# Layer-0 MLP sums kept unscaled until the last group, and a reordered final norm and output store

A Trainium2 kernel in raw Bass, reviewed for correctness before it was run.

## The reference

~~~python
import math
import jax, jax.numpy as jnp
from jax import lax
import numpy as np
D_MODEL = 1024
BATCH = 1
SEQ = 512
DEPTH = 2
N_A_LAYERS = DEPTH // 2
N_B_LAYERS = DEPTH - N_A_LAYERS
LRU_WIDTH = D_MODEL
LRU_BLOCKS = 8
LRU_BLOCK_W = LRU_WIDTH // LRU_BLOCKS
CONV_W = 4
LRU_C = 8.0
N_HEADS = 8
HEAD_DIM = D_MODEL // N_HEADS // 2
V_DIM = 2 * HEAD_DIM
QK_WIDTH = N_HEADS * 2 * HEAD_DIM
V_WIDTH = N_HEADS * V_DIM
D_FF = 4 * D_MODEL
Q_BLOCK = 128
NORM_EPS = 1e-6
SUBLN_EPS = 1e-5
kernel_name = "hawk_yoco_diff_attention_trunk"
def rmsnorm(x, g, eps=NORM_EPS):
    x32 = x.astype(jnp.float32)
    y = x32 * lax.rsqrt(jnp.mean(x32 * x32, axis=-1, keepdims=True) + eps)
    return (y * g.astype(jnp.float32)).astype(x.dtype)
def alibi_slopes(n_heads):
    return jnp.asarray(np.array([2.0 ** (-8.0 * (h + 1) / n_heads) for h in range(n_heads)], dtype=np.float32))
def sq_relu_mlp(h, w1, w2):
    u = jax.nn.relu(h @ w1)
    return (u * u) @ w2
def _lru_combine(c1, c2):
    a1, b1 = c1
    a2, b2 = c2
    return a1 * a2, a2 * b1 + b2
def recurrent_block(h, w_in, b_in, conv_w, conv_b, gate_w, gate_b, lam, w_out):
    B, S, _ = h.shape
    xy = h @ w_in + b_in
    xb, yb = jnp.split(xy, 2, axis=-1)
    gate = jax.nn.gelu(yb)
    xc = lax.conv_general_dilated(
        xb, conv_w[:, None, :], window_strides=(1,), padding=((CONV_W - 1, 0),),
        dimension_numbers=('NWC', 'WIO', 'NWC'), feature_group_count=LRU_WIDTH) + conv_b
    x32 = xc.astype(jnp.float32)
    xg = x32.reshape(B, S, LRU_BLOCKS, LRU_BLOCK_W)
    g = jnp.einsum('bsnc,gncd->gbsnd', xg, gate_w.astype(jnp.float32)).reshape(2, B, S, LRU_WIDTH)
    g = g + gate_b.astype(jnp.float32)[:, None, None, :]
    r = jax.nn.sigmoid(g[0])
    i = jax.nn.sigmoid(g[1])
    log_a = -LRU_C * r * jax.nn.softplus(-lam.astype(jnp.float32))
    a = jnp.exp(log_a)
    bx = jnp.sqrt(-jnp.expm1(2.0 * log_a)) * (i * x32)
    _, hs = lax.associative_scan(_lru_combine, (a, bx), axis=1)
    return (hs.astype(h.dtype) * gate) @ w_out
def diff_attention(h, w_q, lam_vecs, subln_g, w_o, k, v, slopes, lam_init):
    B, S, _ = h.shape
    nb = S // Q_BLOCK
    q = (h @ w_q).reshape(B, nb, Q_BLOCK, N_HEADS, 2, HEAD_DIM).transpose(1, 0, 2, 3, 4, 5)
    lv = lam_vecs.astype(jnp.float32)
    lam = jnp.exp(jnp.sum(lv[0] * lv[1])) - jnp.exp(jnp.sum(lv[2] * lv[3])) + lam_init
    scale = HEAD_DIM ** -0.5
    key_pos = jnp.arange(S)
    def block(args):
        qb, bi = args
        q_pos = bi * Q_BLOCK + jnp.arange(Q_BLOCK)
        rel = q_pos[:, None] - key_pos[None, :]
        bias = jnp.where(rel[None] >= 0, -slopes[:, None, None] * rel[None].astype(jnp.float32), -jnp.inf)
        s = jnp.einsum('bqhcd,bkhcd->bhcqk', qb, k).astype(jnp.float32) * scale
        p = jax.nn.softmax(s + bias[None, :, None], axis=-1)
        w = p[:, :, 0] - lam * p[:, :, 1]
        return jnp.einsum('bhqk,bkhe->bqhe', w.astype(v.dtype), v)
    o = lax.map(block, (q, jnp.arange(nb)))
    o = o.transpose(1, 0, 2, 3, 4).reshape(B, S, N_HEADS, V_DIM)
    o = rmsnorm(o, subln_g, SUBLN_EPS) * (1.0 - lam_init)
    return o.reshape(B, S, V_WIDTH) @ w_o
def setup_inputs(seed: int = 0) -> dict:
    key = jax.random.key(seed)
    ks = jax.random.split(key, 24)
    f32 = jnp.float32
    nA, nB = N_A_LAYERS, N_B_LAYERS
    res_scale = (2.0 * DEPTH) ** -0.5
    def nrm(k, shape, fan_in, extra=1.0):
        return jax.random.normal(k, shape, f32) * (fan_in ** -0.5) * extra
    def gain(k, shape):
        return 1.0 + 0.02 * jax.random.normal(k, shape, f32)
    a0 = jax.random.uniform(ks[0], (nA, LRU_WIDTH), f32, 0.9, 0.999)
    s0 = a0 ** (1.0 / LRU_C)
    a_lambda = jnp.log(s0) - jnp.log1p(-s0)
    return {
        "x": jax.random.normal(ks[1], (BATCH, SEQ, D_MODEL), f32),
        "a_norm": gain(ks[2], (nA, D_MODEL)),
        "a_w_in": nrm(ks[3], (nA, D_MODEL, 2 * LRU_WIDTH), D_MODEL),
        "a_b_in": 0.01 * jax.random.normal(ks[4], (nA, 2 * LRU_WIDTH), f32),
        "a_conv_w": nrm(ks[5], (nA, CONV_W, LRU_WIDTH), CONV_W),
        "a_conv_b": 0.01 * jax.random.normal(ks[6], (nA, LRU_WIDTH), f32),
        "a_gate_w": nrm(ks[7], (nA, 2, LRU_BLOCKS, LRU_BLOCK_W, LRU_BLOCK_W), LRU_BLOCK_W),
        "a_gate_b": 0.01 * jax.random.normal(ks[8], (nA, 2, LRU_WIDTH), f32),
        "a_lambda": a_lambda,
        "a_w_out": nrm(ks[9], (nA, LRU_WIDTH, D_MODEL), LRU_WIDTH, res_scale),
        "kv_norm": gain(ks[10], (D_MODEL,)),
        "w_kv": nrm(ks[11], (D_MODEL, QK_WIDTH + V_WIDTH), D_MODEL),
        "b_norm": gain(ks[12], (nB, D_MODEL)),
        "b_w_q": nrm(ks[13], (nB, D_MODEL, QK_WIDTH), D_MODEL),
        "b_lam": 0.1 * jax.random.normal(ks[14], (nB, 4, HEAD_DIM), f32),
        "b_subln": gain(ks[15], (nB, V_DIM)),
        "b_w_o": nrm(ks[16], (nB, V_WIDTH, D_MODEL), V_WIDTH, res_scale),
        "mlp_norm": gain(ks[17], (DEPTH, D_MODEL)),
        "mlp_w1": nrm(ks[18], (DEPTH, D_MODEL, D_FF), D_MODEL),
        "mlp_w2": nrm(ks[19], (DEPTH, D_FF, D_MODEL), D_FF, res_scale),
        "final_norm": gain(ks[20], (D_MODEL,)),
    }
def reference(x, a_norm, a_w_in, a_b_in, a_conv_w, a_conv_b, a_gate_w, a_gate_b, a_lambda, a_w_out,
              kv_norm, w_kv, b_norm, b_w_q, b_lam, b_subln, b_w_o,
              mlp_norm, mlp_w1, mlp_w2, final_norm):
    B, S, _ = x.shape
    slopes = alibi_slopes(N_HEADS)
    k = None
    v = None
    for l in range(DEPTH):
        if l < N_A_LAYERS:
            x = x + recurrent_block(rmsnorm(x, a_norm[l]), a_w_in[l], a_b_in[l], a_conv_w[l], a_conv_b[l],
                                    a_gate_w[l], a_gate_b[l], a_lambda[l], a_w_out[l])
        else:
            j = l - N_A_LAYERS
            lam_init = 0.8 - 0.6 * math.exp(-0.3 * l)
            x = x + diff_attention(rmsnorm(x, b_norm[j]), b_w_q[j], b_lam[j], b_subln[j], b_w_o[j],
                                   k, v, slopes, lam_init)
        x = x + sq_relu_mlp(rmsnorm(x, mlp_norm[l]), mlp_w1[l], mlp_w2[l])
        if l == N_A_LAYERS - 1:
            kv = rmsnorm(x, kv_norm) @ w_kv
            k = kv[..., :QK_WIDTH].reshape(B, S, N_HEADS, 2, HEAD_DIM)
            v = kv[..., QK_WIDTH:].reshape(B, S, N_HEADS, V_DIM)
    return rmsnorm(x, final_norm)
_drawn_inputs = setup_inputs
def setup_inputs(seed=0):
    import zlib
    import numpy as np
    out = dict(_drawn_inputs(seed))
    spreads = {}
    factors = {'a_norm': 8.0,
     'a_b_in': 3.252,
     'a_conv_b': 3.303,
     'a_gate_b': 8.0,
     'kv_norm': 26.019,
     'b_norm': 25.632,
     'b_subln': 64.0,
     'mlp_norm': 10.268,
     'final_norm': 8.734,
     'b_lam': 4.408}
    for name, (base, spread) in spreads.items():
        noise = np.random.default_rng([zlib.crc32(name.encode()), seed]).standard_normal(out[name].shape)
        drawn = base * np.exp(spread * noise) if base else spread * noise
        out[name] = __import__('jax').numpy.asarray(drawn.astype(out[name].dtype))
    for name, factor in factors.items():
        out[name] = (out[name] * factor).astype(out[name].dtype)
    return out
~~~

## The kernel before

This version passed the check below.

Parts that the change does not touch are left out, as marked.

~~~python
import math
from contextlib import ExitStack
import numpy as np
import concourse.bass as bass
from concourse import mybir
P = 128
D = 1024
S = 512
NCH = D // P
HEADS = 8
HEAD_DIM = D // HEADS // 2
V_DIM = 2 * HEAD_DIM
D_FF = 4 * D
GROUPS = D_FF // D
CONV_W = 4
PAD = CONV_W - 1
TILE = NCH * P
QB = S // P
NORM_EPS = 1e-6
SUBLN_EPS = 1e-5
LRU_C = 8.0
LAM_INIT = 0.8 - 0.6 * math.exp(-0.3)
GELU_C = math.sqrt(2.0 / math.pi)
GELU_CUBIC = 0.044715
SLOPE_0 = 2.0 ** (-8.0 / HEADS)
MASKED = 3.0e38
IN_ORDER = ("x0", "x1", "x2", "x3", "x4", "y0", "x5", "y1", "x6", "y2", "x7", "y3", "y4", "y5", "y6", "y7")
XT = [IN_ORDER.index(f"x{m}") for m in range(NCH)]
YT = [IN_ORDER.index(f"y{m}") for m in range(NCH)]
T_OUT = len(IN_ORDER)
NOP = 7
HALF = S // 2
PAIRS = NCH // 2
NPROD = 7
H11, H21, H22, T1, T2, T3, T4 = range(NOP)
BANKS_UP = ((0, 1), (2, 3), (6, 7))
UP = ((H11, 0, True), (T1, 1, True), (T2, 0, False), (H21, 2, True), (T3, 0, False), (H22, 1, False),
      (T4, 0, False))
DOWN = ((0, 0), (1, 1), (0, 1), (0, 1), (1, 1), (0, 0), (1, 0))
FRESH = (0, 1, 5)
FIRST_SUM = (0, 1, 2, 6)
BANKS_SUM = ((4, 5), (6, 7))
SLOTS = 4
PER = 4 * NPROD
T_MLP0 = T_OUT + NCH
T_V = T_MLP0 + PER * GROUPS
T_QK = T_V + NCH
T_O = T_QK + 2 * HEADS
T_MLP1 = T_O + NCH
TILES = T_MLP1 + PER * GROUPS
SOURCES = (None, ("q2", 0, 1, 0), ("q2", 0, 1, 1), None, ("q1", 0, 1, 0), ("q2", 0, 2, 0), None,
           ("q1", 1, 1, 0), ("q1", 1, 1, 2), ("q1", 1, 2, 0), None, ("q2", 1, 3, 0), None, ("q1", 1, 3, 0))
SUMS = {"q1": 3, "q2": 3}
R_PER = 10
R_MLP0 = T_MLP0
R_V = R_MLP0 + R_PER * GROUPS
R_MLP1 = R_V + T_MLP1 - T_V
B_MLP0 = T_MLP0
B_KV = B_MLP0
B_V = B_KV + NCH
SHIFT = T_V - B_V
# ... lines 62 to 73 left out
RING_TILES = [t for t in range(TILES) if quarter_of(t) is None]
assert len(RING_TILES) == R_MLP1 + R_PER * GROUPS
RING_OF = {t: r for r, t in enumerate(RING_TILES)}
HALVES = (slice(0, S), slice(S, D))
A11, A12, A21, A22, B12, B11, B22, B21 = range(0, 16, 2)
W_PER = 2 * NCH
W_MLP = (T_MLP0, T_MLP0 + W_PER * GROUPS + T_MLP1 - T_V)
def stored_tile(layer, g, place):
    return W_MLP[layer] + W_PER * g + place
KV_ORDER = (4, 5, 6, 7, 0, 1, 2, 3)
O_A = 0
O_Y = O_A + NCH
O_M0 = O_Y + NCH
O_U0 = O_M0 + 3 * PAIRS
O_KV = O_U0 + NOP * GROUPS
O_Q = O_KV + NCH
O_ATT = O_Q + NCH
# ... lines 91 to 97 left out
COLS = {}
# ... lines 99 to 104 left out
NCOLS = _at
BANK_COLS, BANK_STATS = 6, 7
BANK_GATES = ((4, 5), (6, 7))
BANK_SCORES, BANK_T, BANK_O = 2, 6, 7
BANKS_TURN = (4, 5)
RING = 4
WARM_UP = 2
RAWS = 2
OPEN = 3
OPEN_ATT = 4
def build(nc, x_t, weights, gate_weights, vectors, lam_vecs, final_gain, out):
    F32 = mybir.dt.float32
    F32R = mybir.dt.float32r
    ACT = mybir.ActivationFunctionType
    ALU = mybir.AluOpType
    keep = ExitStack()
    with keep:
        def sb(name, shape, dt, stack=keep):
            return stack.enter_context(nc.sbuf_tensor(name, shape, dt))
        def sem(name):
            return keep.enter_context(nc.semaphore(name))
# ... lines 126 to 210 left out
        ps = keep.enter_context(nc.psum_tensor("ps", [P, 8, S], F32))
# ... lines 212 to 267 left out
        quarter_in = {q: [sem(f"{q}_in{n}") for n in range(2)] for q in ("q1", "q2")}
        sum_in = {q: [sem(f"{q}_sum_in{n}") for n in range(2)] for q in ("q1", "q2")}
        quarter_added = sem("quarter_added")
        x_raw_done = sem("x_raw_done")
        x_sum_done = sem("x_sum_done")
        up_copied = sem("up_copied")
        up_added = sem("up_added")
        relu_done = sem("relu_done")
        squared = sem("squared")
        a_sum_done = sem("a_sum_done")
        scale_done = sem("scale_done")
        y_read = sem("y_read")
        turned = sem("turned")
        turned_read = sem("turned_read")
        gain_in = sem("gain_in")
        rows_mm = sem("rows_mm")
        row_squares = sem("row_squares")
        row_sum = sem("row_sum")
        row_ln = sem("row_ln")
        row_guess = sem("row_guess")
        row_rstd = sem("row_rstd")
        gained = sem("gained")
        out_dve = sem("out_dve")
        out_act = sem("out_act")
        stored = sem("stored")
        act_own = sem("act_own")
        dve_own = sem("dve_own")
# ... lines 295 to 306 left out
        QUARTERS = {"q1": q1, "q2": q2}
# ... lines 308 to 311 left out
        def quarter_adds(layer, g, n, half):
            return 4 * (layer * GROUPS + g) + 2 * n + half + 1
        def sums_read(layer, g, i):
            return NPROD * (layer * GROUPS + g) + i + 1
        block = keep.enter_context(nc.Block())
        @block.sync
        def _(sp):
            def load_half(t, n):
                ks = slice(n * TILE // 2, (n + 1) * TILE // 2)
                sp.dma_start(w_raw[:, t, ks], weights[t][:, ks]).then_inc(half_in[2 * t + n], 16)
            def load_x(m):
                sp.dma_start(x[:, m, :], x_t[m]).then_inc(x_in[m], 16)
            load_x(0)
            load_half(0, 0)
# ... lines 326 to 331 left out
            def load_ring(r, tile):
                sp.wait_ge(wlo_done, RING_TILES[r - RAWS] + 1)
                sp.dma_start(w_raw[:, r % RAWS, :], weights[tile]).then_inc(raw_in[r % RAWS], 16)
            def load_group(layer, g):
                r = (R_MLP0, R_MLP1)[layer] + R_PER * g
# ... lines 337 to 340 left out
                for half in range(2):
                    sp.wait_ge(quarter_added, quarter_adds(layer, g, 0, half))
                    load_ring(r + 2 + half, stored_tile(layer, g, A12 + half))
                two(r + 4, A22)
                two(r + 6, B22)
                two(r + 8, B21)
            for r in range(RAWS, R_MLP0):
                load_ring(r, r)
            for g in range(GROUPS):
                load_group(0, g)
            for r in range(R_V, R_MLP1):
                load_ring(r, W_MLP[1] - R_MLP1 + r)
            for g in range(GROUPS):
                load_group(1, g)
            sp.wait_ge(tile_done, down_tile(1, GROUPS - 1, 0))
            sp.dma_start(gain_rows[:, :], final_gain).then_inc(gain_in, 16)
            for n, tok in enumerate((0, 1, 2, 3)):
                for half, done in ((1, out_act), (0, out_dve)):
                    sp.wait_ge(done, n + 1)
                    sp.dma_start(out[tok][:, HALVES[half]], y[:, tok, HALVES[half]]).then_inc(stored, 16)
            sp.wait_ge(stored, 16 * QB * 2)
        @block.gpsimd
        def _(pool):
            own = Own(pool, pool_own)
            own.step(nc.gpsimd.memset(ones[:, :], 1.0))
            own.step(nc.gpsimd.memset(three_halves[:, :], 1.5))
            own.step(nc.gpsimd.memset(eps_col[:, :], NORM_EPS))
            own.wait()
            nc.gpsimd.memset(cols[:, 0, 0:1], 0.0).then_inc(consts_done, 1)
            pool.wait_ge(vec_in, 16)
            taps = [vec[:, COLS["conv_w"] + j * NCH:COLS["conv_w"] + (j + 1) * NCH] for j in range(CONV_W)]
            b_x = vec[:, COLS["b_in"]:COLS["b_in"] + NCH]
            for j in range(PAD):
                own.step(nc.gpsimd.tensor_scalar(pad[:, :, j:j + 1].rearrange("p m o -> p (m o)"), b_x, -1.0, 0.0, ALU.mult, ALU.add))
            own.step(nc.gpsimd.tensor_tensor(conv_c[:, :], taps[0], taps[1], ALU.add))
            for j in range(2, CONV_W):
                own.wait()
                own.step(nc.gpsimd.tensor_tensor(conv_c[:, :], conv_c[:, :], taps[j], ALU.add))
            own.wait()
            own.step(nc.gpsimd.tensor_tensor(conv_c[:, :], conv_c[:, :], b_x, ALU.mult))
# ... lines 381 to 384 left out
            def accumulate(n, layer):
                for m in range(2, NCH):
                    pool.wait_ge(sq_done, n * NCH + m + 1)
                    if m > 3 or layer:
                        pool.wait_ge(squares_in[m % 2], 16 * ((PAIRS - 1) * layer + m // 2 - 1))
                    nc.gpsimd.dma_start((acc, rstd)[m % 2][:, :], work[:, m % 4, :],
                                        accum_op=ALU.add).then_inc(squares_in[m % 2], 16)
            def add_quarter(layer, g, q, place, split=None, loaded=None, added=None):
                for half in range(2):
                    if loaded is not None:
                        pool.wait_ge(quarter_in[q][half], quarter_loads(layer, g, loaded))
                    if split is not None:
                        pool.wait_ge(wlo_done, split + half + 1)
                    if added is not None:
                        pool.wait_ge(quarter_added, quarter_adds(layer, g, added, half))
                    nc.gpsimd.dma_start(QUARTERS[q][:, half, :], weights[stored_tile(layer, g, place + half)],
                                        accum_op=ALU.add).then_inc(sum_in[q][half], 16)
            def load_quarter(layer, g, q, place, split):
                for half in range(2):
                    if split is not None:
                        pool.wait_ge(wlo_done, split + half + 1)
                    else:
                        pool.wait_ge(tile_done, (T_OUT, T_O)[layer])
                    nc.gpsimd.dma_start(QUARTERS[q][:, half, :],
                                        weights[stored_tile(layer, g, place + half)]).then_inc(quarter_in[q][half], 16)
# ... lines 410 to 426 left out
            def constants():
# ... lines 428 to 431 left out
                nc.gpsimd.affine_select(out=ident[:, :], in_=ident[:, :], compare_op=ALU.not_equal,
                                        fill=1.0, base=0, pattern=[[-1, P]],
                                        channel_multiplier=1).then_inc(consts_done, 1)
                own.step(nc.gpsimd.affine_select(out=bias[:, :], in_=bias[:, :], compare_op=ALU.is_ge,
                                                 fill=MASKED, base=S - P, pattern=[[-1, S]],
                                                 channel_multiplier=1))
                own.wait()
                nc.gpsimd.tensor_scalar(bias[:, :], bias[:, :], SLOPE_0, 0.0, ALU.mult,
                                        ALU.add).then_inc(consts_done, 1)
            add_others(0, 0)
            constants()
            for g in range(1, GROUPS):
                add_first(0, g)
                add_others(0, g)
            add_first(1, 0)
            accumulate(N_M1, 1)
            add_others(1, 0)
            for g in range(1, GROUPS):
                add_first(1, g)
                add_others(1, g)
            pool.wait_ge(gain_in, 16)
            for tok in range(QB):
                pool.wait_ge(row_squares, tok + 1)
                nc.gpsimd.tensor_tensor(y[:, tok, HALVES[1]], y[:, tok, HALVES[1]],
                                        gain_rows[:, HALVES[1]], ALU.mult).then_inc(gained, 1)
        @block.scalar
        def _(act):
            own = Own(act, act_own)
            def split_hi(t):
                if t >= TILES:
                    return
                quarter = quarter_of(t)
                if quarter is None:
                    r = RING_OF[t]
                    act.wait_ge(raw_in[r % RAWS], 16 * (r // RAWS))
                    src = w_raw[:, r % RAWS, :]
                else:
# ... lines 469 to 475 left out
                if t >= RING:
                    act.wait_ge(tile_done, t - RING + 1)
                nc.scalar.activation(w_hi[:, t % RING, :], src, ACT.Copy).then_inc(whi_done, 1)
            def operand_hi(dst, m, gain):
                nc.scalar.activation(dst[:, m, :], x[:, m, :], ACT.Copy,
                                     scale=gain).then_inc(ohi_done, 1)
            def square(layer, m):
                if m >= 6:
# ... lines 484 to 490 left out
            def take_log(g, psum, k):
                nc.scalar.activation(g, psum, ACT.Ln, scale=1.0 / D, bias=eps_col[:, 0:1]).then_inc(ln_done, 1)
            def take_root(g, k):
                act.wait_ge(ln_done, k + 1)
                nc.scalar.activation(g, g, ACT.Exp, scale=-0.5).then_inc(guess_done, 1)
            def norm_guess(n):
                act.wait_ge(stats_done, n + 1)
# ... lines 498 to 509 left out
            def half_hi(t, n):
                ks = slice(n * TILE // 2, (n + 1) * TILE // 2)
                act.wait_ge(half_in[2 * t + n], 16)
                nc.scalar.activation(w_hi[:, t, ks], w_raw[:, t, ks],
                                     ACT.Copy).then_inc(whi_done if n else first_hi, 1)
            def first_hi_of(m):
                act.wait_ge(x_in[m], 16)
# ... lines 517 to 535 left out
            act.wait_ge(decay_done, 1)
            nc.scalar.activation(small[:, 1, :], small[:, 0, :], ACT.Exp, scale=-1.0).then_inc(decay_done, 1)
            for m in range(4, NCH):
                first_square(m)
# ... lines 540 to 552 left out
            def tanh(m):
                act.wait_ge(gates_act, m + 1)
                act.wait_ge(ix_done, m + 1)
                nc.scalar.activation(lru_v[:, m, :], lru_r[:, m, :], ACT.Tanh,
                                     scale=small[:, 8, m:m + 1]).then_inc(tanh_done, 1)
            def decay_exp(m):
                act.wait_ge(tanh_done, m + 1)
                nc.scalar.activation(lru_r[:, m, :], lru_r[:, m, :], ACT.Exp,
                                     scale=small[:, 9, m:m + 1]).then_inc(lru_exp, 1)
            def root(m):
                act.wait_ge(lru_q, m + 1)
                nc.scalar.activation(lru_v[:, m, :], lru_v[:, m, :], ACT.Sqrt,
                                     scale=-1.0).then_inc(sqrt_done, 1)
                nc.scalar.activation(lru_r[:, m, :], lru_r[:, m, :], ACT.Copy, scale=-1.0,
                                     bias=1.0).then_inc(lru_a, 1)
# ... lines 568 to 571 left out
            def gated_hi(c):
                act.wait_ge(hs_done, c + 1)
                nc.scalar.activation(out_hi[:, c, :], lru_v[:, c, :], ACT.Copy).then_inc(ohi_done, 1)
            act.wait_ge(consts_done, 1)
            split_hi(4)
# ... lines 577 to 651 left out
            def residual_step(layer, t, b, n, gains):
                raw = x_raw[layer]
                def sums_hi(j):
                    act.wait_ge(x_sum_done, layer * PAIRS + j + 1)
                    nc.scalar.activation(x_hi[:, T1:, j, :], x_sum[layer][:, j % 3, :, :],
                                         ACT.Copy).then_inc(ohi_done, 1)
                for m in range(NCH):
                    j = m // 2
# ... lines 660 to 662 left out
                    nc.scalar.activation(raw[:, m, :, :].rearrange("p n s -> p (n s)"), x[:, m, :], ACT.Copy,
                                         scale=col(gains[0], gains[1] + m)).then_inc(x_raw_done, 1)
                    if m % 2 == 0:
                        if j:
                            sums_hi(j - 1)
                        act.wait_ge(x_raw_done, layer * NCH + m + 1)
                        nc.scalar.activation(x_hi[:, H11, j, :], raw[:, m, 0, :], ACT.Copy).then_inc(ohi_done, 1)
                    else:
                        act.wait_ge(x_raw_done, layer * NCH + m + 1)
                        nc.scalar.activation(x_hi[:, H21:H22 + 1, j, :], raw[:, m, :, :],
                                             ACT.Copy).then_inc(ohi_done, 1)
                    if m == NCH - 1:
                        split_hi(t + m + RING)
# ... lines 676 to 680 left out
            def copied(layer, g, n):
                i, to, pair, last = ((0, r11, 0, 4), (1, r22, 1, 6), (2, r12, 0, 4))[n]
                act.wait_ge(tile_done, up_tile(layer, g, 2 * i + 1) + 1)
                if g:
                    act.wait_ge(olo_done, o_act(layer, g - 1, last) + 1)
                elif layer:
                    act.wait_ge(olo_done, o_x(layer, n + 1, T1) + 1)
                nc.scalar.activation(to[:, :], up_banks(pair), ACT.Copy).then_inc(up_copied, 1)
            def activated(layer, g, n):
                group = layer * GROUPS + g
# ... lines 691 to 694 left out
                else:
                    act.wait_ge(tile_done, down_tile(layer, g, 0))
                    if g:
                        act.wait_ge(olo_done, o_act(layer, g - 1, 5) + 1)
                ins = nc.scalar.activation(to, src, ACT.Relu, scale=sign).then_inc(relu_done, 1)
                act.wait_ge(relu_done, 4 * group + n + 1)
                nc.scalar.activation(to, to, ACT.Square).then_inc(squared, 1)
            def act_hi(layer, g, i):
                group = layer * GROUPS + g
# ... lines 704 to 706 left out
                    act.wait_ge(a_sum_done, 4 * group + i)
                elif i == 0:
                    act.wait_ge(squared, 4 * group + 1)
                    if g == 0:
                        act.wait_ge(olo_done, (O_U0, O_U1)[layer])
                else:
                    act.wait_ge(squared, 4 * group + 4)
                if k >= SLOTS:
                    gg, ii = divmod(k - SLOTS, NOP)
                    act.wait_ge(tile_done, down_tile(gg // GROUPS, gg % GROUPS, 2 * ii + 1) + 1)
                nc.scalar.activation(a_hi[:, k % SLOTS, :, :].rearrange("p n s -> p (n s)"), src,
                                     ACT.Copy).then_inc(ohi_done, 1)
            def turned_rows(n):
                for f in (2 * n, 2 * n + 1):
                    act.wait_ge(turned, NCH + f + 1)
                    if f == 0:
                        act.wait_ge(olo_done, O_U1)
                    tok, half = divmod(f, 2)
                    nc.scalar.activation(y[:, tok, HALVES[half]], ps[:, BANKS_TURN[f % 2], :],
                                         ACT.Copy).then_inc(turned_read, 1)
            def mlp(layer, g, between=None):
                for s in range(PER):
                    if s in (2, 4, 6):
                        copied(layer, g, s // 2 - 1)
                    if s == 14:
                        activated(layer, g, 3)
                    if s or g:
                        split_hi(up_tile(layer, g, s + RING - 1))
                    if (g, s) == (0, 4):
                        norm_guess((N_M0, N_M1)[layer])
                    if (layer, g) == (1, 0) and s in (2, 4, 6, 8):
                        turned_rows(s // 2 - 1)
                    if s in (8, 10, 12):
                        activated(layer, g, s // 2 - 4)
                    for i, at in enumerate((9, 13, 14, 15, 19, 20, 21)):
                        if s == at:
                            act_hi(layer, g, i)
                    if between is not None:
                        between(s)
            def kv_operand(i):
                act.wait_ge(bank_read, B_KV + i + 1)
                operand_hi(h_hi, KV_ORDER[i], col("kv_norm", KV_ORDER[i]))
            def kv_early(s):
# ... lines 750 to 770 left out
            def query_hi(h):
                act.wait_ge(bank_read, T_QK - SHIFT + 2 * h + 1)
                nc.scalar.activation(kq_hi[1][:, h % 2, :], kq[:, h % 2, 1, :], ACT.Copy).then_inc(kq_hi_done, 1)
            def key_hi(h):
                act.wait_ge(bank_read, T_QK - SHIFT + 2 * h + 2)
                nc.scalar.activation(kq_hi[0][:, h % 2, :], kq[:, h % 2, 0, :], ACT.Copy).then_inc(kq_hi_done, 1)
            def exps(h, j, maps=(0, 1)):
                a = QB * h + j
# ... lines 779 to 786 left out
            def transposed(h, j):
# ... lines 788 to 792 left out
                nc.scalar.activation(prob_t[:, j % 2, 0:n], ps[:, BANK_T, 0:n],
                                     ACT.Copy).then_inc(trans_read, 1)
            def rows(j):
                return slice((QB - 1 - j) * P, (QB - j) * P)
# ... lines 797 to 802 left out
            def sub_guess_of(h):
# ... lines 804 to 806 left out
                nc.scalar.activation(o_stats[:, h % 2, 2, :], o_stats[:, h % 2, 2, :], ACT.Exp,
                                     scale=-0.5).then_inc(sub_guess, 1)
            def scaled(h):
                act.wait_ge(sub_rstd, h + 1)
# ... lines 811 to 816 left out
            def attended_hi(h):
                act.wait_ge(back_mm, h + 1)
                nc.scalar.activation(att_hi[:, h, :], ps[:, BANK_T, :], ACT.Copy,
                                     scale=lam_s[:, 6:7]).then_inc(ohi_done, 1)
            act.wait_ge(sub_gain_done, 1)
            query_hi(0)
# ... lines 823 to 888 left out
            def row_square(tok, half):
                nonlocal squares_of_rows
                n, squares_of_rows = squares_of_rows, squares_of_rows + 1
                if n >= 4:
                    act.wait_ge(row_squares, n - 3)
                nc.scalar.activation(work[:, n % 4, :], y[:, tok, HALVES[half]], ACT.Square,
                                     accum_out=row_sq[:, half, tok:tok + 1]).then_inc(row_squares, 1)
            def row_guess_of(tok):
                one = slice(tok, tok + 1)
                act.wait_ge(row_sum, tok + 1)
                nc.scalar.activation(row_norm[:, 1, one], row_norm[:, 0, one], ACT.Ln, scale=1.0 / D,
                                     bias=eps_col[:, 0:1]).then_inc(row_ln, 1)
                act.wait_ge(row_ln, tok + 1)
                nc.scalar.activation(row_norm[:, 1, one], row_norm[:, 1, one], ACT.Exp,
                                     scale=-0.5).then_inc(row_guess, 1)
            def scaled_rows(tok):
                act.wait_ge(gained, tok + 1)
                act.wait_ge(row_rstd, tok + 1)
                nc.scalar.activation(y[:, tok, HALVES[1]], y[:, tok, HALVES[1]], ACT.Copy,
                                     scale=row_norm[:, 4, tok:tok + 1]).then_inc(out_act, 1)
            def rows_early(s):
                for i, toks, half in ((3, (0, 1), 1), (4, (2, 3), 1), (5, (0, 1), 0)):
                    if s == 2 * NPROD + 2 * i + 3:
                        if i == 3:
                            act.wait_ge(olo_done, o_act(1, GROUPS - 1, 5) + 1)
                        act.wait_ge(y_read, sums_read(1, GROUPS - 1, i))
                        for tok in toks:
                            row_square(tok, half)
                        if half == 0:
                            for tok in toks:
                                row_guess_of(tok)
            for g in range(GROUPS):
                mlp(1, g, rows_early if g == GROUPS - 1 else None)
            def last_square(tok):
                act.wait_ge(y_read, sums_read(1, GROUPS - 1, NPROD - 1) + tok - 2)
                row_square(tok, 0)
            for tok in range(2):
                scaled_rows(tok)
            for tok in range(2, QB):
                last_square(tok)
                row_guess_of(tok)
                scaled_rows(tok)
        @block.vector
        def _(dve):
            own = Own(dve, dve_own)
            def split_lo(t):
                if t >= TILES:
                    return
                quarter = quarter_of(t)
                if quarter is None:
                    src = w_raw[:, RING_OF[t] % RAWS, :]
                else:
                    _, _, (q, _, _, _), half = quarter
                    src = QUARTERS[q][:, half, :]
# ... lines 943 to 997 left out
            def norm_newton(n):
# ... lines 999 to 1009 left out
                if n in (N_M0, N_M1):
                    nc.vector.tensor_tensor(scale2[:, 0, :], rstd_col[:, :], rstd_col[:, :], ALU.mult)
                    nc.vector.scalar_tensor_tensor(out=scale2[:, 1, :], in0=rstd_col[:, :], scalar=-1.0,
                                                   in1=rstd_col[:, :], op0=ALU.mult,
                                                   op1=ALU.mult).then_inc(scale_done, 1)
            def decay():
                dve.wait_ge(decay_done, 2)
# ... lines 1017 to 1229 left out
            def quarter_sum(layer, g, n, half):
# ... lines 1231 to 1237 left out
                dve.wait_ge(wlo_done, t + half + 1)
                nc.vector.tensor_tensor(to[:, half, :], to[:, half, :], other, ALU.add).then_inc(quarter_added, 1)
            def up_sum(layer, g, n):
                i, to, pair = ((3, r11, 2), (4, r22, 0), (5, r12, 1))[n]
# ... lines 1242 to 1244 left out
                banks = ps[:, BANKS_UP[pair][0]:BANKS_UP[pair][1] + 1, :].rearrange("p n s -> p (n s)")
                nc.vector.tensor_tensor(to[:, :], to[:, :], banks, ALU.add).then_inc(up_added, 1)
            def act_sum(layer, g, i):
                group = layer * GROUPS + g
                if i == 1:
                    dve.wait_ge(squared, 4 * group + 3)
                    if group:
                        dve.wait_ge(olo_done, o_act(*divmod(group - 1, GROUPS), 3) + 1)
                    ins = nc.vector.tensor_tensor(a_sum, r22[:, :], r12[:, :], ALU.subtract)
                elif i == 4:
# ... lines 1255 to 1259 left out
                    dve.wait_ge(olo_done, o_act(layer, g, i - 1) + 1)
                    ins = nc.vector.scalar_tensor_tensor(out=a_sum, in0=a_sum if i == 2 else r21, scalar=-1.0,
                                                         in1=r11[:, :] if i == 2 else a_sum,
                                                         op0=ALU.mult, op1=ALU.subtract)
                ins.then_inc(a_sum_done, 1)
            def act_lo(layer, g, i):
                k = NOP * (layer * GROUPS + g) + i
                src = (r11[:, :], a_sum, a_sum, a_sum, r12[:, :], r21, r22[:, :])[i]
                dve.wait_ge(ohi_done, o_act(layer, g, i) + 1)
                nc.vector.tensor_tensor(a_lo[:, k % SLOTS, :, :].rearrange("p n s -> p (n s)"), src,
                                        a_hi[:, k % SLOTS, :, :].rearrange("p n s -> p (n s)"),
                                        ALU.subtract).then_inc(olo_done, 1)
            def add_bank(layer, g, i, n):
                tokens, half = DOWN[i]
                tok = 2 * tokens + n
                bank = ps[:, BANKS_SUM[i % 2][n], :]
                to = y[:, tok, HALVES[half]]
                if layer == 0 and g == 0 and i in FIRST_SUM:
                    return nc.vector.tensor_scalar(to, bank, scale2[:, half, tok:tok + 1], None, ALU.mult)
                return nc.vector.scalar_tensor_tensor(out=to, in0=bank, scalar=scale2[:, half, tok:tok + 1],
                                                      in1=to, op0=ALU.mult, op1=ALU.add)
            def add_product(layer, g, i):
                dve.wait_ge(tile_done, down_tile(layer, g, 2 * i + 1) + 1)
                if i or g:
                    dve.wait_ge(y_read, sums_read(layer, g, i - 1))
                add_bank(layer, g, i, 0)
                add_bank(layer, g, i, 1).then_inc(y_read, 1)
            def add_rows(tok):
                dve.wait_ge(rows_mm, tok - 1)
                dve.wait_ge(y_read, sums_read(1, GROUPS - 1, NPROD - 2))
                add_bank(1, GROUPS - 1, NPROD - 1, tok - 2).then_inc(y_read, 1)
            def mlp(layer, g, after=None):
                last = (layer, g) == (0, GROUPS - 1)
                def split(s):
                    if s < PER - 2 or not last:
                        split_lo(up_tile(layer, g, s + RING - 1))
                quarter_sum(layer, g, 0, 0)
                if g:
                    split(0)
                quarter_sum(layer, g, 0, 1)
                if g:
                    add_product(layer, g - 1, NPROD - 1)
                for s in range(1, 8):
                    split(s)
# ... lines 1304 to 1314 left out
                split(12)
                quarter_sum(layer, g, 1, 1)
                act_sum(layer, g, 1)
                split(13)
                act_lo(layer, g, 1)
                act_sum(layer, g, 2)
                split(14)
                act_lo(layer, g, 2)
                act_sum(layer, g, 3)
                split(15)
                if (layer, g) == (1, 0):
                    dve.wait_ge(turned_read, 2 * QB)
                if g == 0:
                    dve.wait_ge(scale_done, layer + 1)
                add_product(layer, g, 0)
                add_product(layer, g, 1)
                split(16)
                act_lo(layer, g, 3)
                split(17)
                act_sum(layer, g, 4)
                split(18)
                add_product(layer, g, 2)
                split(19)
                act_lo(layer, g, 4)
                split(20)
                act_lo(layer, g, 5)
# ... lines 1341 to 1553 left out
            residual_step(1, T_O)
            def row_sum_of(tok):
                one = slice(tok, tok + 1)
                dve.wait_ge(row_squares, (5, 6, 7, 8)[tok])
                nc.vector.tensor_tensor(row_norm[:, 0, one], row_sq[:, 0, one], row_sq[:, 1, one],
                                        ALU.add).then_inc(row_sum, 1)
                dve.wait_ge(row_sum, tok + 1)
                own.step(nc.vector.tensor_scalar(row_norm[:, 2, one], row_norm[:, 0, one], -0.5 / D,
                                                 -0.5 * NORM_EPS, ALU.mult, ALU.add))
            def row_newton(tok):
                one = slice(tok, tok + 1)
                guess = row_norm[:, 1, one]
# ... lines 1566 to 1568 left out
                                                        in1=row_norm[:, 2, one], op0=ALU.mult, op1=ALU.mult))
                own.wait()
                nc.vector.scalar_tensor_tensor(out=row_norm[:, 4, one], in0=row_norm[:, 3, one], scalar=1.5,
                                               in1=guess, op0=ALU.add, op1=ALU.mult).then_inc(row_rstd, 1)
            def normed_rows(tok, cs):
                dve.wait_ge(row_rstd, tok + 1)
                nc.vector.scalar_tensor_tensor(out=y[:, tok, cs], in0=y[:, tok, cs],
                                               scalar=row_norm[:, 4, tok:tok + 1], in1=gain_rows[:, cs],
                                               op0=ALU.mult, op1=ALU.mult).then_inc(out_dve, 1)
            for g in range(GROUPS):
                mlp(1, g)
            dve.wait_ge(gain_in, 16)
            for tok in range(2):
                row_sum_of(tok)
            for tok in range(2):
                row_newton(tok)
            for tok in range(2):
                normed_rows(tok, HALVES[0])
            for tok in range(2, QB):
                add_rows(tok)
                row_sum_of(tok)
                row_newton(tok)
                normed_rows(tok, HALVES[0])
        @block.tensor
        def _(pe):
            def passes(bank, slot, hi, lo, k, parts=(0, 1, 2)):
                ws = slice(k * P, (k + 1) * P)
                pairs = ((w_hi, hi), (w_hi, lo), (w_lo, hi))
                for n in parts:
                    w, o = pairs[n]
                    ins = nc.tensor.matmul(ps[:, bank, :], w[:, slot, ws], o[:, k, :],
                                           start=(k == 0 and n == 0), stop=(k == NCH - 1 and n == 2))
                return ins
            def tile_starts(t, free):
                pe.wait_ge(wlo_done, t + 1)
# ... lines 1604 to 1679 left out
            def mlp_up(layer, g):
                group = layer * GROUPS + g
                for i, (op, pair, fresh) in enumerate(UP):
# ... lines 1683 to 1694 left out
                    elif i == 3:
                        if g:
                            pe.wait_ge(y_read, sums_read(layer, g - 1, 5))
                        else:
                            pe.wait_ge(sums_copied, (N_M0 + 1, N_M1 + 2)[layer])
# ... lines 1700 to 1736 left out
            def turn_y(i):
# ... lines 1738 to 1741 left out
                ins.then_inc(turned, 1)
            def product_passes(bank, slot, a_slot, half, jj, n, first, end, goes_on):
                j = 2 * half + jj
                ts, ws = slice(n * P, (n + 1) * P), slice(jj * S, (jj + 1) * S)
# ... lines 1746 to 1750 left out
            def mlp_down(layer, g):
                group = layer * GROUPS + g
                for i in range(NPROD):
                    if (layer, g, i) == (0, GROUPS - 1, NPROD - 1):
                        pe.wait_ge(relu_done, 4 * GROUPS)
                        pe.wait_ge(up_added, 3 * GROUPS)
                        pe.wait_ge(consts_done, 2)
                        pe.wait_ge(y_read, sums_read(layer, g, 4))
                        for n in range(4):
                            turn_y(n)
                    for half in range(2):
                        t = down_tile(layer, g, 2 * i + half)
                        pe.wait_ge(wlo_done, t + 1)
                        if half == 0:
# ... lines 1765 to 1767 left out
                            if i >= 2:
                                pe.wait_ge(y_read, sums_read(layer, g, i - 2))
                            elif g:
                                pe.wait_ge(y_read, sums_read(layer, g - 1, (6, 5)[i]))
                            elif i == 1:
                                pe.wait_ge(scale_done, layer + 1)
                            if (layer, g, i) == (1, 0, 0):
                                pe.wait_ge(turned_read, 2 * QB)
# ... lines 1776 to 1805 left out
            for s in range(4):
                tile_starts(T_V + s, B_KV + 4)
                for kk in range(2):
                    pe.wait_ge(olo_done, O_KV + 2 * s + kk + 1)
                    ins = value_part(0, s, kk, range(QB))
                    if s == 0 and kk == 0:
                        pe.wait_ge(y_read, sums_read(0, GROUPS - 1, NPROD - 1))
                        for n in range(4, NCH):
                            turn_y(n)
# ... lines 1815 to 1973 left out
def kernel(**inputs):
# ... lines 1975 to 2017 left out
    args = [nc.dram_tensor(n, v.shape, f32, kind="ExternalInput").ap() for n, v in arrays.items()]
    out = nc.dram_tensor("y_t", [QB, P, D], f32, kind="ExternalOutput").ap()
# ... lines 2020 to 2024 left out
~~~

## The change

In layer 0 the down products of the first three groups are added to `y` straight from two PSUM banks in one Vector instruction. ScalarE multiplies `y` by the squared norm factor once, early in the last group, and only that group still scales each product. At the end of the kernel the gain multiply moves from GpSimd to VectorE, and rows 0 and 1 are finished entirely on VectorE. The last steps of the two engines are interleaved and the stores reordered, with the final one issued from the ScalarE queue, so that less is left after the last matmul.

~~~diff
--- before.py
+++ after.py
@@ -276,8 +276,9 @@
         squared = sem("squared")
         a_sum_done = sem("a_sum_done")
         scale_done = sem("scale_done")
         y_read = sem("y_read")
+        y_times_scale = sem("y_times_scale")
         turned = sem("turned")
         turned_read = sem("turned_read")
         gain_in = sem("gain_in")
         rows_mm = sem("rows_mm")
@@ -353,13 +354,23 @@
             for g in range(GROUPS):
                 load_group(1, g)
             sp.wait_ge(tile_done, down_tile(1, GROUPS - 1, 0))
             sp.dma_start(gain_rows[:, :], final_gain).then_inc(gain_in, 16)
-            for n, tok in enumerate((0, 1, 2, 3)):
-                for half, done in ((1, out_act), (0, out_dve)):
-                    sp.wait_ge(done, n + 1)
-                    sp.dma_start(out[tok][:, HALVES[half]], y[:, tok, HALVES[half]]).then_inc(stored, 16)
-            sp.wait_ge(stored, 16 * QB * 2)
+            def store(tok, cs):
+                sp.dma_start(out[tok][:, cs], y[:, tok, cs]).then_inc(stored, 16)
+            sp.wait_ge(out_dve, 1)
+            store(0, slice(0, D))
+            sp.wait_ge(out_dve, 2)
+            store(2, HALVES[0])
+            sp.wait_ge(out_act, 1)
+            store(2, HALVES[1])
+            sp.wait_ge(out_dve, 3)
+            store(1, HALVES[0])
+            sp.wait_ge(out_dve, 4)
+            store(3, HALVES[0])
+            sp.wait_ge(out_dve, 5)
+            store(1, HALVES[1])
+            sp.wait_ge(stored, 16 * 7)
         @block.gpsimd
         def _(pool):
             own = Own(pool, pool_own)
             own.step(nc.gpsimd.memset(ones[:, :], 1.0))
@@ -448,13 +459,8 @@
             add_others(1, 0)
             for g in range(1, GROUPS):
                 add_first(1, g)
                 add_others(1, g)
-            pool.wait_ge(gain_in, 16)
-            for tok in range(QB):
-                pool.wait_ge(row_squares, tok + 1)
-                nc.gpsimd.tensor_tensor(y[:, tok, HALVES[1]], y[:, tok, HALVES[1]],
-                                        gain_rows[:, HALVES[1]], ALU.mult).then_inc(gained, 1)
         @block.scalar
         def _(act):
             own = Own(act, act_own)
             def split_hi(t):
@@ -715,8 +721,15 @@
                     gg, ii = divmod(k - SLOTS, NOP)
                     act.wait_ge(tile_done, down_tile(gg // GROUPS, gg % GROUPS, 2 * ii + 1) + 1)
                 nc.scalar.activation(a_hi[:, k % SLOTS, :, :].rearrange("p n s -> p (n s)"), src,
                                      ACT.Copy).then_inc(ohi_done, 1)
+            def scaled_result(f):
+                tok, half = divmod(f, 2)
+                if f == 0:
+                    act.wait_ge(scale_done, 1)
+                    act.wait_ge(y_read, sums_read(0, GROUPS - 2, NPROD - 1))
+                to = y[:, tok, HALVES[half]]
+                nc.scalar.activation(to, to, ACT.Copy, scale=scale2[:, half, tok:tok + 1]).then_inc(y_times_scale, 1)
             def turned_rows(n):
                 for f in (2 * n, 2 * n + 1):
                     act.wait_ge(turned, NCH + f + 1)
                     if f == 0:
@@ -733,8 +746,11 @@
                     if s or g:
                         split_hi(up_tile(layer, g, s + RING - 1))
                     if (g, s) == (0, 4):
                         norm_guess((N_M0, N_M1)[layer])
+                    if (layer, g) == (0, GROUPS - 1) and 1 <= s <= 4:
+                        scaled_result(2 * s - 2)
+                        scaled_result(2 * s - 1)
                     if (layer, g) == (1, 0) and s in (2, 4, 6, 8):
                         turned_rows(s // 2 - 1)
                     if s in (8, 10, 12):
                         activated(layer, g, s // 2 - 4)
@@ -901,9 +917,9 @@
                 act.wait_ge(row_ln, tok + 1)
                 nc.scalar.activation(row_norm[:, 1, one], row_norm[:, 1, one], ACT.Exp,
                                      scale=-0.5).then_inc(row_guess, 1)
             def scaled_rows(tok):
-                act.wait_ge(gained, tok + 1)
+                act.wait_ge(gained, tok - 1)
                 act.wait_ge(row_rstd, tok + 1)
                 nc.scalar.activation(y[:, tok, HALVES[1]], y[:, tok, HALVES[1]], ACT.Copy,
                                      scale=row_norm[:, 4, tok:tok + 1]).then_inc(out_act, 1)
             def rows_early(s):
@@ -921,14 +937,16 @@
                 mlp(1, g, rows_early if g == GROUPS - 1 else None)
             def last_square(tok):
                 act.wait_ge(y_read, sums_read(1, GROUPS - 1, NPROD - 1) + tok - 2)
                 row_square(tok, 0)
-            for tok in range(2):
-                scaled_rows(tok)
-            for tok in range(2, QB):
-                last_square(tok)
-                row_guess_of(tok)
-                scaled_rows(tok)
+            last_square(2)
+            row_guess_of(2)
+            last_square(3)
+            scaled_rows(2)
+            row_guess_of(3)
+            scaled_rows(3)
+            act.wait_ge(out_act, 2)
+            nc.scalar.dma_start(out[QB - 1][:, HALVES[1]], y[:, QB - 1, HALVES[1]]).then_inc(stored, 16)
         @block.vector
         def _(dve):
             own = Own(dve, dve_own)
             def split_lo(t):
@@ -1268,27 +1286,35 @@
                 dve.wait_ge(ohi_done, o_act(layer, g, i) + 1)
                 nc.vector.tensor_tensor(a_lo[:, k % SLOTS, :, :].rearrange("p n s -> p (n s)"), src,
                                         a_hi[:, k % SLOTS, :, :].rearrange("p n s -> p (n s)"),
                                         ALU.subtract).then_inc(olo_done, 1)
-            def add_bank(layer, g, i, n):
+            def add_bank(i, n):
                 tokens, half = DOWN[i]
                 tok = 2 * tokens + n
-                bank = ps[:, BANKS_SUM[i % 2][n], :]
                 to = y[:, tok, HALVES[half]]
-                if layer == 0 and g == 0 and i in FIRST_SUM:
-                    return nc.vector.tensor_scalar(to, bank, scale2[:, half, tok:tok + 1], None, ALU.mult)
-                return nc.vector.scalar_tensor_tensor(out=to, in0=bank, scalar=scale2[:, half, tok:tok + 1],
+                return nc.vector.scalar_tensor_tensor(out=to, in0=ps[:, BANKS_SUM[i % 2][n], :],
+                                                      scalar=scale2[:, half, tok:tok + 1],
                                                       in1=to, op0=ALU.mult, op1=ALU.add)
             def add_product(layer, g, i):
                 dve.wait_ge(tile_done, down_tile(layer, g, 2 * i + 1) + 1)
                 if i or g:
                     dve.wait_ge(y_read, sums_read(layer, g, i - 1))
-                add_bank(layer, g, i, 0)
-                add_bank(layer, g, i, 1).then_inc(y_read, 1)
+                if layer or g == GROUPS - 1:
+                    add_bank(i, 0)
+                    add_bank(i, 1).then_inc(y_read, 1)
+                    return
+                tokens, half = DOWN[i]
+                to = y[:, 2 * tokens:2 * tokens + 2, HALVES[half]]
+                banks = ps[:, BANKS_SUM[i % 2][0]:BANKS_SUM[i % 2][1] + 1, :]
+                if g == 0 and i in FIRST_SUM:
+                    ins = nc.vector.tensor_copy(to, banks)
+                else:
+                    ins = nc.vector.tensor_tensor(to, to, banks, ALU.add)
+                ins.then_inc(y_read, 1)
             def add_rows(tok):
                 dve.wait_ge(rows_mm, tok - 1)
                 dve.wait_ge(y_read, sums_read(1, GROUPS - 1, NPROD - 2))
-                add_bank(1, GROUPS - 1, NPROD - 1, tok - 2).then_inc(y_read, 1)
+                add_bank(NPROD - 1, tok - 2).then_inc(y_read, 1)
             def mlp(layer, g, after=None):
                 last = (layer, g) == (0, GROUPS - 1)
                 def split(s):
                     if s < PER - 2 or not last:
@@ -1323,10 +1349,12 @@
                 act_sum(layer, g, 3)
                 split(15)
                 if (layer, g) == (1, 0):
                     dve.wait_ge(turned_read, 2 * QB)
-                if g == 0:
-                    dve.wait_ge(scale_done, layer + 1)
+                if (layer, g) == (1, 0):
+                    dve.wait_ge(scale_done, 2)
+                if last:
+                    dve.wait_ge(y_times_scale, 2 * QB)
                 add_product(layer, g, 0)
                 add_product(layer, g, 1)
                 split(16)
                 act_lo(layer, g, 3)
@@ -1577,19 +1605,29 @@
                                                op0=ALU.mult, op1=ALU.mult).then_inc(out_dve, 1)
             for g in range(GROUPS):
                 mlp(1, g)
             dve.wait_ge(gain_in, 16)
-            for tok in range(2):
-                row_sum_of(tok)
-            for tok in range(2):
-                row_newton(tok)
-            for tok in range(2):
-                normed_rows(tok, HALVES[0])
-            for tok in range(2, QB):
-                add_rows(tok)
-                row_sum_of(tok)
-                row_newton(tok)
-                normed_rows(tok, HALVES[0])
+            def gained_rows(tok):
+                dve.wait_ge(row_squares, tok + 1)
+                nc.vector.tensor_tensor(y[:, tok, HALVES[1]], y[:, tok, HALVES[1]], gain_rows[:, HALVES[1]],
+                                        ALU.mult).then_inc(gained, 1)
+            gained_rows(2)
+            gained_rows(3)
+            add_rows(2)
+            row_sum_of(0)
+            row_sum_of(1)
+            row_newton(0)
+            row_newton(1)
+            row_sum_of(2)
+            normed_rows(0, slice(0, D))
+            add_rows(3)
+            row_newton(2)
+            normed_rows(2, HALVES[0])
+            row_sum_of(3)
+            normed_rows(1, HALVES[0])
+            row_newton(3)
+            normed_rows(3, HALVES[0])
+            normed_rows(1, HALVES[1])
         @block.tensor
         def _(pe):
             def passes(bank, slot, hi, lo, k, parts=(0, 1, 2)):
                 ws = slice(k * P, (k + 1) * P)
~~~

## The check

The check is the build for the chip, then a run in the instruction-level simulator with its race detector on. The run must end, and the outputs must be finite and agree with the reference within bounds. The ways it can end:

A. it passes
B. a data race: two accesses to the same memory (SBUF, PSUM or DRAM) that nothing orders, a PSUM bank conflict among them
C. a semaphore race: a wait that different increments can meet, or an increment or clear that is not ordered with a wait and can change what the wait sees
D. deadlock or hang: instructions wait on each other for ever, whether the build finds the cycle, the simulator stops, or the run times out
E. NaN or inf turns up in an output or on the way
F. wrong values: finite, but they differ from the reference by more than the check allows
G. a read of memory that was never written or still holds another tile's data, or an access out of bounds
H. the build refuses the kernel: no space, an operand or instruction that the hardware rules do not allow, or a check of the builder such as low-precision accumulation
I. the chip stops the program with an error

## The review, before the run

**Deferred scaling, algebra.** Each half has one factor, `scale2[:, half, tok]`, with the sign of half 1 inside it. Scaling the sum of groups 0–2 and then adding group 3 as bank × scale + y is therefore exact up to rounding. `FIRST_SUM` (0, 1, 2, 6) maps through `DOWN` to (0,0), (1,1), (0,1), (1,0), so every quarter of `y` is copied before it is added to.

**Who touches `y`.**
- `scaled_result(0)` waits for `sums_read(0, 2, 6)` = 21, the last raw sum. VectorE adds that product at the start of `mlp(0, 3)` with g−1 = 2, so it takes the raw path.
- Steps s = 1..4 cover f = 0..7, giving eight increments. VectorE waits for `2 * QB` = 8 before `add_product(0, 3, 0)`.
- The transposes wait on `y_read`, which VectorE raises only after that wait.

**`scale2`.**
- The VectorE wait on `scale_done` is gone for layer 0, but no raw product reads `scale2`.
- Group 3 is ordered through ScalarE's `act.wait_ge(scale_done, 1)` and then `y_times_scale`.
- The layer-1 rewrite of `scale2` comes after the same wait on VectorE. Layer 1 keeps `scale_done, 2`.
- The first `scale2` write carries no increment of its own, only the second does. The passing version already used that pattern across engines in the paired `add_bank` calls.

**Deadlock at s = 1.** ScalarE stops until VectorE has done two `quarter_sum` calls, `split(0)` and product 6 of group 2. At this point in VectorE's order, only low splits through place 3 have been issued. ScalarE has already issued the high splits for places 3 and 4, and group 2's operands and tiles are complete. No cycle is visible, though part of `quarter_sum` is not shown.

**Wide instruction.** `y[:, 2t:2t+2, half]` and `ps[:, 4:6, :]` or `ps[:, 6:8, :]` are both [P, 2, 512]. There is one PSUM input, and `up_sum` already spans two banks. There is still one `y_read` increment per product, so PE's bank-reuse waits keep their numbers.

**Tail counts.**
- `row_squares` runs tok0h1, 1h1, 2h1, 3h1, 0h0, 1h0, 2h0, 3h0. `gained_rows(2)` and `gained_rows(3)` wait for 3 and 4, after the unscaled squares are read. `row_sum_of` waits for 5..8.
- `gained` reaches 1 and 2, and `scaled_rows` waits for `tok - 1` = 1 and 2.
- `row_sum`, `row_guess` and `row_rstd` still advance in order 0, 1, 2, 3.
- `y_read` reaches 56 and 57 through `add_rows`, matching `last_square`.

**Tail deadlock.** ScalarE's `row_guess_of(0)` now waits behind VectorE's `add_rows(2)`, which needs `rows_mm` 1. ScalarE's last split (s = 24) and last `act_hi` (s = 21) come earlier, so PE is free to finish. Then the chain runs: square 2, sum 2, guess 2; add 3, square 3; newton 2, scaled 2; sum 3, guess 3, newton 3. No engine waits for something behind itself.

**Tail races.** `normed_rows(0, slice(0, D))` overwrites both halves after `row_squares` ≥ 5. Rows 2 and 3 of half 0 return to VectorE through ScalarE's squares 7 and 8, which also orders the read after write. Gain is applied once everywhere: rows 0 and 1 and half 0 of rows 2 and 3 in `normed_rows`, half 1 of rows 2 and 3 in `gained_rows`.

**Stores.** `out_dve` 1..5 stands for row 0, 2h0, 1h0, 3h0, 1h1, and SP's order matches. `out_act` 1 is 2h1. ScalarE waits for `out_act` 2 before sending 3h1. Six SP stores plus one make 7 × 16. Two queues share `stored`, but the only wait is for the full total, so no subset can satisfy it.

**Other.** One more semaphore is taken. The raw fp32 sums stay far from overflow.

The place that deserves the least trust is ScalarE's new stall at s = 1 in group 3, because it adds a ScalarE wait on VectorE next to unseen quarter-sum waits.

A 0.87, B 0.04, C 0.02, D 0.03, E 0.005, F 0.02, G 0.005, H 0.01, I 0.00

Forecast: A

## The result

The version passed the check. It also gave the right result on a Trainium2 chip.

## Why

The version passed in the simulator and gave the right result on a chip. The lines below account for that; no variant with a part removed is shown, so each slip named here is not run.

**Deferred scaling.** For layer 0, groups 0 to 2 take the new branch after `if layer or g == GROUPS - 1:` and copy or add bare banks. Group 3 still multiplies each bank by `scale2`. The earlier sum is multiplied once, so old and new parts carry the same factor. Had groups 0 to 2 kept `add_bank`, their sums would have been scaled twice.

**When ScalarE may scale `y`.** `act.wait_ge(y_read, sums_read(0, GROUPS - 2, NPROD - 1))` is 7·2 + 6 + 1 = 21, the last raw product. Waiting for 20 would let product 6 of group 2, tokens 2 and 3 of half 0, be added while ScalarE rewrites the same quarters.

**When VectorE may add again.** Eight `scaled_result` calls at s = 1 to 4 meet `dve.wait_ge(y_times_scale, 2 * QB)`. That wait comes after `act_lo(layer, g, 2)` in VectorE's code. `act_lo` for i = 2 needs the `act_hi` that ScalarE issues at s = 14, later in ScalarE's code than s = 4. ScalarE is therefore already past the scaling, and the wait cannot hang.

**ScalarE's stall at s = 1.** ScalarE waits at s = 1, after issuing the high splits of places 3 and 4. VectorE raises count 21 after two `quarter_sum` calls and `split(0)`, which is the low split of place 3. What the printed code shows VectorE to need from ScalarE there lies before the stall in ScalarE's code. The waits inside `quarter_sum` that are left out above are covered only by the run.

**`scale2` without VectorE's old wait.** Raw products do not read it. Group 3's read is ordered by `scale_done` to ScalarE and `y_times_scale` back. The layer-1 rewrite follows that same wait.

**Two banks at once.** `BANKS_SUM` gives banks 4 and 5 or 6 and 7, next to each other. Destination and banks are both [P, 2, 512], with one PSUM input. The Trainium skill's PSUM page allows VectorE at most one PSUM tensor input. One increment per product remains, so the waits of TensorE keep their meaning.

**Tail counts.** `gained` now rises only twice, and `scaled_rows` waits for `tok - 1`, which is 1 and 2. The old `tok + 1` would have asked for 3 and 4 and hung ScalarE. `row_squares` reaches 3 and 4 before `gained_rows(2)` and `gained_rows(3)`, so the squares are taken before the gain is applied.

**Tail order.** ScalarE runs square 2, guess 2, square 3, scaled 2, guess 3, scaled 3. VectorE runs add 2, sum 2, add 3, newton 2, sum 3, newton 3. Square 3 needs add 3, which does not need square 3. Scaled 2 needs newton 2, which reads guess 2, and ScalarE issues guess 2 before square 3. Sum 3 needs square 3, which ScalarE issues before its wait for newton 2.

**Stores.** Row 0 goes whole; rows 1 to 3 go in six halves, one from ScalarE. That makes seven transfers and 112, matching `sp.wait_ge(stored, 16 * 7)`. The old 128 would never be reached. `act.wait_ge(out_act, 2)` holds ScalarE's transfer until row 3's second half is written. Both queues share `stored`, but only the full total is awaited.

**Not settled.** The evidence does not show how much margin any wait has in time, nor which of the older waits also order the same accesses.

## On a chip

The check counts a PSUM bank conflict as a data race; on a chip, two engines meeting in one PSUM bank and quadrant raise an error and can spoil data, as the Trainium skill's PSUM page says. Here the chip run was also right, with the bank use of the changed sums ordered through waits such as those on `tile_done` and `y_read`, though it does not show every possible timing.

## The review in hindsight

The forecast was right. What decided it was counting the semaphores that the change touches, among them 21 for the last raw sum, eight scalings, `gained` 1 and 2, `y_read` 56 and 57, and seven stores. The order of ScalarE and VectorE in the tail was then walked without finding a cycle.

One gap is real. "Deadlock at s = 1" studies ScalarE's wait on VectorE but never closes VectorE's own wait for eight. The `act_hi` at s = 14, needed by `act_lo(layer, g, 2)` ahead of that wait, closes it.

"The raw fp32 sums stay far from overflow" was stated without a number; the passing run shows that nothing overflowed, not by how much.

## What to carry to other kernels

When a factor is moved from each addend to the finished sum, list which trips are raw, which are scaled, and check that the one multiplication falls exactly between them on the semaphore count. When work moves to another engine or transfers are merged, recount every increment of the semaphores involved and change each wait to match. For a new wait in both directions between two engines, look for an instruction that the other engine issues after the awaited one and that was already awaited; it settles that one wait, and the opposite wait needs its own check. Where several transfers in flight share a semaphore, a partial count does not tell which of them has landed, as the Trainium skill's DMA page explains; wait for the full total or give each transfer its own semaphore.
